# Semaphore thresholds of the RMS-norm statistics between TensorE and ScalarE in the hybrid S5, dilated-attention and conv-FFN kernel

A Trainium2 kernel in raw Bass, reviewed for correctness before it was run.

## The reference

~~~python
import math
import jax, jax.numpy as jnp
from jax import lax
import numpy as np
D_MODEL = 1024
BATCH = 1
SEQ = 1024
DEPTH = 1
SSM_GROUP = 16
SSM_STATE = 64
SSM_WIDTH = D_MODEL // 2
SSM_GROUPS = SSM_WIDTH // SSM_GROUP
HEAD_DIM = 64
ATTN_PATTERNS = ((128, 1), (512, 4), (2048, 16))
N_PATTERNS = len(ATTN_PATTERNS)
HEADS_PER_PATTERN = (D_MODEL // 2) // HEAD_DIM
N_ATTN_HEADS = N_PATTERNS * HEADS_PER_PATTERN
ATTN_WIDTH = N_ATTN_HEADS * HEAD_DIM
ATTN_OUT = HEADS_PER_PATTERN * HEAD_DIM
BLOCK = 128
N_IN = SSM_WIDTH + 3 * ATTN_WIDTH + 2 * D_MODEL
D_FF = 2816
CONV_WIDTH = 3
EPS = 1e-6
kernel_name = "hybrid_s5_dilated_attn_convffn"
def rmsnorm(t, g):
    tf = t.astype(jnp.float32)
    return tf * lax.rsqrt(jnp.mean(tf * tf, axis=-1, keepdims=True) + EPS) * g.astype(jnp.float32)
def alibi_slopes():
    i = np.arange(1, N_ATTN_HEADS + 1, dtype=np.float32)
    s = np.exp2(-8.0 * i / N_ATTN_HEADS).astype(np.float32)
    return jnp.asarray(s.reshape(HEADS_PER_PATTERN, N_PATTERNS).T)
def s5_scan(u, lam_re, lam_im, log_dt, b_re, b_im, c_re, c_im, d_skip):
    bsz, l, _ = u.shape
    u = u.astype(jnp.float32).reshape(bsz, l, SSM_GROUPS, SSM_GROUP)
    dt = jnp.exp(log_dt.astype(jnp.float32))[:, None]
    lr = lam_re.astype(jnp.float32)
    li = lam_im.astype(jnp.float32)
    mag = jnp.exp(lr * dt)
    ar = mag * jnp.cos(li * dt)
    ai = mag * jnp.sin(li * dt)
    den = lr * lr + li * li
    cr = ((ar - 1.0) * lr + ai * li) / den
    ci = (ai * lr - (ar - 1.0) * li) / den
    br = b_re.astype(jnp.float32)
    bi = b_im.astype(jnp.float32)
    bbar_re = cr[..., None] * br - ci[..., None] * bi
    bbar_im = cr[..., None] * bi + ci[..., None] * br
    bu_re = jnp.einsum('blgc,gpc->lbgp', u, bbar_re)
    bu_im = jnp.einsum('blgc,gpc->lbgp', u, bbar_im)
    a_re = jnp.broadcast_to(ar, (l, 1, SSM_GROUPS, SSM_STATE))
    a_im = jnp.broadcast_to(ai, (l, 1, SSM_GROUPS, SSM_STATE))
    def combine(e1, e2):
        a1r, a1i, b1r, b1i = e1
        a2r, a2i, b2r, b2i = e2
        return (a2r * a1r - a2i * a1i,
                a2r * a1i + a2i * a1r,
                a2r * b1r - a2i * b1i + b2r,
                a2r * b1i + a2i * b1r + b2i)
    _, _, x_re, x_im = lax.associative_scan(combine, (a_re, a_im, bu_re, bu_im), axis=0)
    y = (jnp.einsum('gcp,lbgp->blgc', c_re.astype(jnp.float32), x_re)
         - jnp.einsum('gcp,lbgp->blgc', c_im.astype(jnp.float32), x_im))
    return y.reshape(bsz, l, SSM_WIDTH) + d_skip.astype(jnp.float32) * u.reshape(bsz, l, SSM_WIDTH)
def dilated_window_attention(q, k, v, slopes, window, dilation):
    b, l, h, dh = q.shape
    n = l // dilation
    reach = window // dilation
    nb = -(-n // BLOCK)
    n_pad = nb * BLOCK
    def strided(t):
        t = t.reshape(b, n, dilation, h, dh).transpose(0, 2, 1, 3, 4)
        t = jnp.pad(t, ((0, 0), (0, 0), (0, n_pad - n), (0, 0), (0, 0)))
        return t.reshape(b, dilation, nb, BLOCK, h, dh)
    def with_prev(t):
        prev = jnp.pad(t, ((0, 0), (0, 0), (1, 0), (0, 0), (0, 0), (0, 0)))[:, :, :-1]
        return jnp.concatenate([prev, t], axis=3)
    qb = strided(q)
    kc = with_prev(strided(k))
    vc = with_prev(strided(v)).astype(jnp.float32)
    s = jnp.einsum('brnqhd,brnkhd->brnhqk', qb, kc).astype(jnp.float32)
    qi = jnp.arange(BLOCK)[:, None]
    ki = jnp.arange(2 * BLOCK)[None, :]
    delta = qi + BLOCK - ki
    key_idx = jnp.arange(nb)[:, None] * BLOCK - BLOCK + jnp.arange(2 * BLOCK)[None, :]
    valid = ((delta >= 0) & (delta <= reach))[None] & (key_idx >= 0)[:, None, :]
    bias = -slopes.astype(jnp.float32)[:, None, None] * (delta * dilation).astype(jnp.float32)[None]
    s = jnp.where(valid[None, None, :, None], s + bias[None, None, None], -jnp.inf)
    m = jnp.max(s, axis=-1, keepdims=True)
    p = jnp.exp(s - m)
    den = jnp.sum(p, axis=-1, keepdims=True)
    o = jnp.einsum('brnhqk,brnkhd->brnqhd', p, vc) / jnp.swapaxes(den, 3, 4)
    lse = jnp.swapaxes((m + jnp.log(den))[..., 0], 3, 4)
    o = o.reshape(b, dilation, n_pad, h, dh)[:, :, :n].transpose(0, 2, 1, 3, 4).reshape(b, l, h, dh)
    lse = lse.reshape(b, dilation, n_pad, h)[:, :, :n].transpose(0, 2, 1, 3).reshape(b, l, h)
    return o, lse
def causal_dwconv(t, w, bias):
    f = t.shape[-1]
    y = lax.conv_general_dilated(
        t.astype(jnp.float32), w.astype(jnp.float32)[:, None, :],
        window_strides=(1,), padding=[(w.shape[0] - 1, 0)],
        dimension_numbers=('NWC', 'WIO', 'NWC'), feature_group_count=f)
    return y + bias.astype(jnp.float32)
def setup_inputs(seed: int = 0) -> dict:
    key = jax.random.key(seed)
    ks = jax.random.split(key, 24)
    f32 = jnp.float32
    def nrm(k, shape, scale):
        return jax.random.normal(k, shape, f32) * scale
    gp = (DEPTH, SSM_GROUPS, SSM_STATE)
    return {
        'x': nrm(ks[0], (BATCH, SEQ, D_MODEL), 1.0),
        'norm_mix_g': 1.0 + nrm(ks[1], (DEPTH, D_MODEL), 0.02),
        'w_in': nrm(ks[2], (DEPTH, D_MODEL, N_IN), D_MODEL ** -0.5),
        'ssm_lambda_re': -0.5 * jnp.exp(nrm(ks[3], gp, 0.05)),
        'ssm_lambda_im': jnp.broadcast_to(jnp.pi * jnp.arange(SSM_STATE, dtype=f32), gp) + nrm(ks[4], gp, 0.01),
        'ssm_log_dt': jax.random.uniform(ks[5], (DEPTH, SSM_GROUPS), f32, math.log(1e-3), math.log(1e-1)),
        'ssm_b_re': nrm(ks[6], (DEPTH, SSM_GROUPS, SSM_STATE, SSM_GROUP), (2 * SSM_GROUP) ** -0.5),
        'ssm_b_im': nrm(ks[7], (DEPTH, SSM_GROUPS, SSM_STATE, SSM_GROUP), (2 * SSM_GROUP) ** -0.5),
        'ssm_c_re': nrm(ks[8], (DEPTH, SSM_GROUPS, SSM_GROUP, SSM_STATE), SSM_STATE ** -0.5),
        'ssm_c_im': nrm(ks[9], (DEPTH, SSM_GROUPS, SSM_GROUP, SSM_STATE), SSM_STATE ** -0.5),
        'ssm_d': nrm(ks[10], (DEPTH, SSM_WIDTH), 1.0),
        'glu_w_val': nrm(ks[11], (DEPTH, SSM_WIDTH, D_MODEL), SSM_WIDTH ** -0.5),
        'glu_w_gate': nrm(ks[12], (DEPTH, SSM_WIDTH, D_MODEL), SSM_WIDTH ** -0.5),
        'q_norm_g': 1.0 + nrm(ks[13], (DEPTH, HEAD_DIM), 0.02),
        'k_norm_g': 1.0 + nrm(ks[14], (DEPTH, HEAD_DIM), 0.02),
        'w_attn_up': nrm(ks[15], (DEPTH, ATTN_OUT, D_MODEL), ATTN_OUT ** -0.5),
        'w_out': nrm(ks[16], (DEPTH, D_MODEL, D_MODEL), D_MODEL ** -0.5),
        'norm_ffn_g': 1.0 + nrm(ks[17], (DEPTH, D_MODEL), 0.02),
        'ffn_w_gate': nrm(ks[18], (DEPTH, D_MODEL, D_FF), D_MODEL ** -0.5),
        'ffn_w_up': nrm(ks[19], (DEPTH, D_MODEL, D_FF), D_MODEL ** -0.5),
        'ffn_conv_w': nrm(ks[20], (DEPTH, CONV_WIDTH, D_FF), CONV_WIDTH ** -0.5),
        'ffn_conv_b': nrm(ks[21], (DEPTH, D_FF), 0.01),
        'ffn_w_down': nrm(ks[22], (DEPTH, D_FF, D_MODEL), D_FF ** -0.5),
    }
def reference(x, norm_mix_g, w_in, ssm_lambda_re, ssm_lambda_im, ssm_log_dt, ssm_b_re, ssm_b_im,
              ssm_c_re, ssm_c_im, ssm_d, glu_w_val, glu_w_gate, q_norm_g, k_norm_g, w_attn_up,
              w_out, norm_ffn_g, ffn_w_gate, ffn_w_up, ffn_conv_w, ffn_conv_b, ffn_w_down):
    b, l, _ = x.shape
    slopes = alibi_slopes()
    scale = HEAD_DIM ** -0.5
    for i in range(DEPTH):
        hmix = rmsnorm(x, norm_mix_g[i])
        proj = hmix @ w_in[i].astype(jnp.float32)
        o1 = SSM_WIDTH
        o2 = o1 + 3 * ATTN_WIDTH
        u_ssm = proj[..., :o1]
        qkv = proj[..., o1:o2].reshape(b, l, 3, N_PATTERNS, HEADS_PER_PATTERN, HEAD_DIM)
        gate_a = jax.nn.sigmoid(proj[..., o2:o2 + D_MODEL])
        gate_b = jax.nn.sigmoid(proj[..., o2 + D_MODEL:])
        y_ssm = jax.nn.gelu(s5_scan(u_ssm, ssm_lambda_re[i], ssm_lambda_im[i], ssm_log_dt[i],
                                    ssm_b_re[i], ssm_b_im[i], ssm_c_re[i], ssm_c_im[i], ssm_d[i]),
                            approximate=False)
        y_a = (y_ssm @ glu_w_val[i].astype(jnp.float32)) * jax.nn.sigmoid(y_ssm @ glu_w_gate[i].astype(jnp.float32))
        q = rmsnorm(qkv[:, :, 0], q_norm_g[i]) * scale
        k = rmsnorm(qkv[:, :, 1], k_norm_g[i])
        v = qkv[:, :, 2]
        outs = []
        lses = []
        for g, (window, dilation) in enumerate(ATTN_PATTERNS):
            o_g, lse_g = dilated_window_attention(q[:, :, g], k[:, :, g], v[:, :, g], slopes[g], window, dilation)
            outs.append(o_g)
            lses.append(lse_g)
        wgt = jax.nn.softmax(jnp.stack(lses, axis=0), axis=0)
        o_attn = jnp.sum(wgt[..., None] * jnp.stack(outs, axis=0), axis=0).reshape(b, l, ATTN_OUT)
        y_b = o_attn @ w_attn_up[i].astype(jnp.float32)
        mixed = (gate_a * y_a + gate_b * y_b) @ w_out[i].astype(jnp.float32)
        x = (x.astype(jnp.float32) + mixed).astype(x.dtype)
        hf = rmsnorm(x, norm_ffn_g[i])
        g_pre = causal_dwconv(hf @ ffn_w_gate[i].astype(jnp.float32), ffn_conv_w[i], ffn_conv_b[i])
        ff = (jax.nn.gelu(g_pre, approximate=False) * (hf @ ffn_w_up[i].astype(jnp.float32))) @ ffn_w_down[i].astype(jnp.float32)
        x = (x.astype(jnp.float32) + ff).astype(x.dtype)
    return x
_drawn_inputs = setup_inputs
def setup_inputs(seed=0):
    import zlib
    import numpy as np
    out = dict(_drawn_inputs(seed))
    spreads = {}
    factors = {'norm_mix_g': 6.747,
     'ssm_lambda_re': 8.0,
     'ssm_lambda_im': 2.804,
     'ssm_log_dt': 2.904,
     'ssm_b_re': 3.929,
     'ssm_b_im': 3.977,
     'ssm_c_re': 3.93,
     'ssm_c_im': 4.009,
     'q_norm_g': 8.0,
     'k_norm_g': 8.0,
     'norm_ffn_g': 3.701,
     'ffn_conv_b': 8.0}
    for name, (base, spread) in spreads.items():
        noise = np.random.default_rng([zlib.crc32(name.encode()), seed]).standard_normal(out[name].shape)
        drawn = base * np.exp(spread * noise) if base else spread * noise
        out[name] = __import__('jax').numpy.asarray(drawn.astype(out[name].dtype))
    for name, factor in factors.items():
        out[name] = (out[name] * factor).astype(out[name].dtype)
    return out
~~~

## The kernel before

This version deadlocked:

~~~text
DeadlockException: Deadlock detected!
simulate(): machine quiescent with 63 timeline(s) still parked — deadlock:
  core 0 I-1150: parked on SemWait { wait: SyncWait { sync_type: semaphore, id: 102, ant_name: Some("hi_done"), wait_mode: sem_ge_reg, wait_value: None, wait_reg: Some("Pool_tmp_1147") }, receive_overhead_ns: 35 }
  core 0 I-1152: parked on DeviceAcquire { device: Engine { engine: Pool, component: WAIT_STAGE }, role: OTHER, parts: DeviceParts { mask: 65535, mode: 0 } }
  core 0 I-4366: parked on DeviceAcquire { device: Engine { engine: PE, component: WAIT_STAGE }, role: OTHER, parts: DeviceParts { mask: 65535, mode: 0 } }
  core 0 I-4366: parked on SemWait { wait: SyncWait { sync_type: semaphore, id: 198, ant_name: Some("h_lo"), wait_mode: sem_ge_imm, wait_value: Some(9), wait_reg: None }, receive_overhead_ns: 29 }
  core 0 I-4367: parked on DeviceAcquire { device: Engine { engine: PE, component: WAIT_STAGE }, role: OTHER, parts: DeviceParts { mask: 65535, mode: 0 } }
  core 0 I-4368: parked on DeviceAcquire { device: Engine { engine: PE, component: WAIT_STAGE }, role: OTHER, parts: DeviceParts { mask: 65535, mode: 0 } }
  core 0 I-4369: parked on DeviceAcquire { device: Engine { engine: PE, component: WAIT_STAGE }, role: OTHER, parts: DeviceParts { mask: 65535, mode: 0 } }
  core 0 I-4370: parked on DeviceAcquire { device: Engine { engine: PE, component: WAIT_STAGE }, role: OTHER, parts: DeviceParts { mask: 65535, mode: 0 } }
[cut]
~~~

Parts that the change does not touch are left out, as marked.

~~~python
from contextlib import ExitStack
import numpy as np
import concourse.bass as bass
from concourse import mybir
F32 = mybir.dt.float32
F32R = mybir.dt.float32r
ALU = mybir.AluOpType
ACT = mybir.ActivationFunctionType
P = 128
T = 1024
D = 1024
KC = D // P
HT = 512
DH = 64
HEADS = 8
HP = HEADS // 2
DIL = (1, 4, 16)
NPAT = len(DIL)
REACH = 128
NEG = -1e30
EPS = 1e-6
SSM_W = 512
NGROUP = 32
GC = 16
NST = 64
CH = 8
NCH = T // CH
GB = 8
FF = 2816
NF = FF // P
EXP_LN_SET = 6
# ... lines 32 to 47 left out
def bass_hybrid_block(nc, xT, wblocks, wup, masks, consts, gmix, gffn, gqk, lam, bmat, cmat, dsk, cw, smallc, out):
    ctx = ExitStack()
    with ctx:
        def sem(name):
            return ctx.enter_context(nc.semaphore(name))
        def tensors(stack):
            return lambda name, shape, dt=F32: stack.enter_context(nc.sbuf_tensor(name, shape, dt))
        u_scr = nc.dram_tensor("u_scr", [SSM_W, T], F32).ap()
        y_scr = nc.dram_tensor("y_scr", [SSM_W, T], F32).ap()
        o_scr = nc.dram_tensor("o_scr", [HP, P, T], F32).ap()
        zb_scr = nc.dram_tensor("zb_scr", [KC, P, T], F32).ap()
        x1_scr = nc.dram_tensor("x1_scr", [KC, P, T], F32).ap()
        rt_scr = nc.dram_tensor("rt_scr", [P, 2, NGROUP, NCH + 1], F32).ap()
# ... lines 61 to 175 left out
        bank = [ctx.enter_context(nc.psum_tensor(f"bank{i}", [P, HT], F32)) for i in range(8)]
# ... lines 177 to 181 left out
        dve_c, act_c, pool_c, waits = sem("dve_c"), sem("act_c"), sem("pool_c"), sem("waits")
        xsq_done, xss_used, rs_done, ssx_done = sem("xsq_done"), sem("xss_used"), sem("rs_done"), sem("ssx_done")
        prep_a, prep_b, h_done = sem("prep_a"), sem("prep_b"), sem("h_done")
        rt_ready = sem("rt_ready")
# ... lines 186 to 216 left out
        def natural(ap, g, h):
            dil = DIL[g]
            v = ap.rearrange("p (i r) -> p r i", r=dil)
            return half(ap, h).rearrange("p (r i) -> p r i", r=1) if dil == 1 else v[:, h * dil // 2:(h + 1) * dil // 2, :]
        def split2(ap, g):
            dil = DIL[g]
            return ap.rearrange("p (r i) -> p r i", r=1 if dil == 1 else dil // 2)
        def keys(g, s):
            return 0 if (g == 0 and s > 0) or (g == 1 and s % 2) else P
        def stage_a(eng, slot, ublock, enter=None, leave=None):
            ublock(0, 0)
# ... lines 228 to 244 left out
        def _(sp_):
# ... lines 246 to 294 left out
            def e1(it, first=False, last=False):
# ... lines 296 to 302 left out
                if not last:
                    load(b + 4, wblocks[B_E1 + 2 * it + 2], 0)
                    load(b + 5, wup[2 * it + 2], 1, HT)
                else:
                    load(b + 4, wblocks[48], 0)
                    load(b + 5, wblocks[49], 1)
# ... lines 309 to 351 left out
        def _(pool):
# ... lines 353 to 360 left out
            def slot(n, g, b, a, ag, hp):
                par0 = {0: 1, 1: 0, 2: 1}.get(g)
                for j in range(12):
# ... lines 364 to 366 left out
                    if n is not None and j in (3, 5, 7, 9):
                        gi = (j - 3) // 2
                        pool.wait_ge(rn_done, 4 * n + gi + 1)
                        pool.wait_ge(pev, 2 * (b + gi // 2) + gi % 2 + 1)
                        dst = by_residue((qn if gi < 2 else kn)[g][:, :], g, gi % 2)
                        src = rn[:, gi % 2, :].rearrange("p (i r) -> p i r", r=DIL[g])
                        pool.tensor_tensor(dst, dst, src, ALU.mult).then_inc(nrm_done, 1)
# ... lines 374 to 470 left out
        def _(pe):
# ... lines 472 to 491 left out
            for k in range(KC):
                pe.wait_ge(xsq_done, k + 1)
                sqk = (sq, rn)[k % 2]
                for h in range(2):
                    m_ = nc.tensor.matmul(bank[h][:], ones, sqk[:, h, :], start=k == 0, stop=k == KC - 1)
                m_.then_inc(ssx_done, 1)
            def ublock(hp, n):
                ready(n)
# ... lines 500 to 506 left out
            def slot(n, g, b, a, ag, hp):
                par0 = {0: 1, 1: 0, 2: 1}.get(g)
                for j in range(12):
# ... lines 510 to 521 left out
                    if a is not None:
                        if j in (0, 1):
                            if j == 0:
                                pe.wait_ge(m_read, 2 * a + 1)
                                pe.wait_ge(ln_done, 4 * a + 4)
                                pe.wait_ge(pev, vgroups(ag, hp))
                            else:
                                pe.wait_ge(vev_done, 2 * a + 1)
                            for c in range(4):
                                last = nc.tensor.transpose(b_nb[:, c * P:(c + 1) * P], vt[:, (4 * j + c) * P:(4 * j + c + 1) * P], ident)
                            last.then_inc(vt_done, 1)
                        if j < 8:
                            s0 = keys(ag, j)
                            if j == 0:
                                pe.wait_ge(nrm_done, 4 * a + 4)
                            else:
                                pe.wait_ge(smx_done, 8 * a + j)
                            for x in range(2):
# ... lines 540 to 543 left out
                        if 2 <= j < 10:
                            s_ = j - 2
                            pe.wait_ge(exp_done, 8 * a + s_ + 1)
                            if s_ == 0:
                                pe.wait_ge(d_read, 2 * a + 1)
                            else:
                                pe.wait_ge(tev, 8 * a + s_)
                            for x in range(2):
                                for kb in range(keys(ag, s_) // P, 2):
                                    c = (2 * x + kb) * P
                                    last = nc.tensor.transpose(b_t[:, c:c + P], sp[:, s_ % 4, x, kb * P:(kb + 1) * P], ident)
                            last.then_inc(t_done, 1)
                        if 3 <= j < 11:
                            s_ = j - 3
                            if s_ == 0:
                                pe.wait_ge(vev_done, 2 * a + 2)
                            pe.wait_ge(tev, 8 * a + s_ + 1)
                            k0 = keys(ag, s_) // P
                            for x in range(2):
                                r = slice(DH * x, DH * (x + 1))
                                for kb in range(k0, 2):
                                    c = (2 * x + kb) * P
                                    last = nc.tensor.matmul(b_o[s_ // 4][r, (s_ % 4) * P:(s_ % 4 + 1) * P], vv[ag][:, s_ - 1 + kb, r],
                                                            ptr[:, s_ % 2, c:c + P], start=kb == k0, stop=kb == 1)
                            last.then_inc(pv_done, 1)
                    if n is not None and j in (2, 4, 6, 8):
                        gi = (j - 2) // 2
                        pe.wait_ge(sq_done, 4 * n + gi + 1)
                        if gi == 0:
                            if a is not None:
                                pe.wait_ge(vev_done, 2 * a + 2)
                        else:
                            pe.wait_ge(ln_done, 4 * n + gi)
                        nc.tensor.matmul(b_nb[:], blk_ones, sq[:, gi % 2, :], start=True, stop=True).then_inc(ss_done, 1)
                    if a is not None and j in (9, 11):
                        h = (j - 9) // 2
                        pe.wait_ge(stat_done, 2 * a + h + 1)
                        if h:
                            pe.wait_ge(m_read, 2 * a + 2)
                        elif n is not None:
                            pe.wait_ge(ln_done, 4 * n + 4)
                        for s_ in range(4):
                            last = nc.tensor.transpose(b_nb[:, s_ * P:(s_ + 1) * P], stat[h][:, s_ * P:(s_ + 1) * P], ident)
                        last.then_inc(mt_done, 1)
                    if a is not None and j in (10, 11):
                        h = j - 10
                        if h:
                            pe.wait_ge(d_read, 2 * a + 2)
                        else:
                            pe.wait_ge(tev, 8 * a + 8)
                        for s_ in range(4):
                            last = nc.tensor.transpose(b_t[:, s_ * P:(s_ + 1) * P], stat[h][:, HT + s_ * P:HT + (s_ + 1) * P], ident)
                        last.then_inc(dt_done, 1)
            def vgroups(ag, hp):
                return 20 * hp + {0: 8, 1: 14, 2: 20}[ag]
            stage_a(pe, slot, ublock)
            def e1(it, first=False):
                for step in range(12):
                    p, q = step // 6, step % 6
                    m = 2 * it + p
                    n = B_E1 + 4 * it + 2 * p
                    if q == 0:
                        ready(n)
                    if q == 4:
                        ready(n + 1)
                        if first and p == 0:
                            pe.wait_ge(osplit, HP)
                    if q < 4:
                        h, part = q // 2, q % 2
                        if part == 0:
                            pe.wait_ge(sg_done, 2 * m + h + 1)
                        last = mm3(bank[h][:], 0, cols, range(4 * part, 4 * part + 4), hhi, hlo, h, part == 0, part == 1)
                        if part:
                            last.then_inc(groups, 1)
                    else:
                        h = q - 4
                        pe.wait_ge(zb_done, 2 * m + h + 1)
                        mm3(bank[2 + h][:], 1, cols, range(HP), ohi, olo, h, True, True).then_inc(groups, 1)
                    if step == 0:
                        pe.wait_ge(tb_done, it + 1)
                        if not first:
                            pe.wait_ge(y_ev, 2 * it)
                        for sub in range(2):
                            for q4 in range(4):
                                gl = 4 * sub + q4
                                last = nc.tensor.transpose(bank[4 + sub][:, q4 * P:(q4 + 1) * P], tb[:, gl].rearrange("p n c -> p (n c)"), ident)
                            last.then_inc(tr_done, 1)
                        pe.wait_ge(gt_done, it + 1)
                        for sub in range(2):
                            for q4 in range(4):
                                gl = 4 * sub + q4
                                last = nc.tensor.matmul(bank[6 + sub][0:GC, q4 * P:(q4 + 1) * P], tb[:, gl, 0, :],
                                                        gg[:, gl, 0:CH].rearrange("p n c -> p (n c)"), start=True, stop=True)
                        last.then_inc(kt_done, 1)
                    if step == 3:
                        pe.wait_ge(w1_done, 2 * it + 2)
                        pe.wait_ge(kt_ev, it + 1)
                        pe.wait_ge(u_in, 16 * CH * (it + 1))
                        for sub in range(2):
                            for q4 in range(4):
                                gl = 4 * sub + q4
                                nc.tensor.matmul(bank[4 + 2 * sub][:, q4 * P:(q4 + 1) * P], w1[:, gl], uu[:, gl], start=True, stop=True)
                                last = nc.tensor.matmul(bank[5 + 2 * sub][:, q4 * P:(q4 + 1) * P], w1p[:, gl], uu[:, gl], start=True, stop=True)
                            last.then_inc(v_done, 1)
                    if step == 8:
                        pe.wait_ge(state_done, it + 1)
                        pe.wait_ge(m_in, 16 * CH * (it + 1))
                        pe.wait_ge(gp_done, it + 1)
                        for sub in range(2):
                            for q4 in range(4):
                                gl = 4 * sub + q4
                                ps = bank[4 + sub][:, q4 * P:(q4 + 1) * P]
                                nc.tensor.matmul(ps, mm_[:, gl], uu[:, gl], start=True, stop=False)
                                nc.tensor.matmul(ps, gg[:, gl, 1:].rearrange("p n c -> p (n c)"), ww[:, gl], start=False, stop=False)
                                last = nc.tensor.matmul(ps, gp[:, gl].rearrange("p n c -> p (n c)"), wt[:, gl], start=False, stop=True)
                            last.then_inc(y_done, 1)
            pe.wait_ge(d_read, 2 * 12 + 1)
            e1(0, first=True)
            with pe.Fori(1, 3) as it:
                e1(it)
            e1(3)
            with pe.Fori(0, KC) as m:
                n = B_E2 + 2 * m
                ready(n)
                for h in range(2):
                    pe.wait_ge(sga_done, 2 * m + h + 1)
                    mm3(bank[h][:], 0, cols, range(KC), hhi, hlo, h, True, True).then_inc(groups, 1)
                ready(n + 1)
                pe.wait_ge(ysplit, HP)
                for w in range(2):
                    for h in range(2):
                        pe.wait_ge(t2_done, 2 * m + h + 1)
                        mm3(bank[2 + 2 * w + h][:], 1, lambda k: (4 * w + k) * P, range(HP), yhi, ylo, h, True, True).then_inc(groups, 1)
            def out_block(m2, p):
                ready(B_F + 2 * m2 + p)
                for h in range(2):
                    pe.wait_ge(x1_done, 4 * m2 + 2 * p + h + 1)
                    mm3(bank[2 * p + h][:], p, cols, range(KC), hhi, hlo, h, True, True).then_inc(groups, 1)
            ready(B_F)
            by_chunk(zs_lo, 0, [(bank[h], 0, h) for h in range(2)])
            out_block(0, 1)
            with pe.Fori(1, KC // 2) as m2:
                for p in range(2):
                    out_block(m2, p)
            pe.wait_ge(acc_done, KC - 2)
            for h in range(2):
                nc.tensor.matmul(bank[4 + h][:], ones, half(ssq[:], h), start=True, stop=False)
            for h in range(2):
                pe.wait_ge(xsq_done, KC + 2 * KC - 1 + h)
                nc.tensor.matmul(bank[4 + h][:], ones, half(sqb1[:, 1, :], h), start=False, stop=True).then_inc(ssx_done, 1)
            def ffn_pair(f2, p):
                n = B_G + 4 * f2 + 2 * p
                for w in range(2):
                    ready(n + w)
                    for h in range(2):
                        pe.wait_ge((gcopy, ff_done)[w], 4 * f2 + 2 * p + h + 1)
                        mm3(bank[4 * p + 2 * w + h][:], w, cols, range(KC), hhi, hlo, h, True, True).then_inc(groups, 1)
            ready(B_G + 1)
            by_chunk(h_lo, KC, [(bank[2 * w + h], w, h) for w in range(2) for h in range(2)])
            ffn_pair(0, 1)
            with pe.Fori(1, NF // 2) as f2:
                for p in range(2):
                    ffn_pair(f2, p)
            def down(idx, par, start=False, stop=False, free=None):
                ready(B_D + idx)
                for c in range(2):
                    pe.wait_ge(fs_lo, 2 * idx + c + 1)
                    for m in range(4):
                        for h in range(2):
                            if free and c == 0:
                                pe.wait_ge(out_ready, 2 * m + h + 1)
                            last = mm3(bank[2 * m + h][:], par, lambda k: c * HT + m * P, [c], fhi, flo, h,
                                       start and c == 0, stop and c == 1)
                    last.then_inc((down_used, groups)[c], 1)
            pe.wait_ge(ff_done, 2 * NF + 4)
            for mh in range(2):
                i0 = 11 * mh
                down(i0, mh, start=True, free=mh)
                with pe.Fori(0, 4) as j:
                    for q in range(2):
                        down(i0 + 1 + 2 * j + q, (mh + 1 + q) % 2)
                down(i0 + 9, (mh + 1) % 2)
                down(i0 + 10, mh, stop=True)
        @block.scalar
        def _(act):
            def exp_ln_set():
                act.add_instruction(mybir.InstLoadActFuncSet(
                    name=nc.get_next_instruction_name(), engine=act.engine, act_func_set_id=EXP_LN_SET))
            chain = Chain(act, act_c)
            exp_ln_set()
            act.wait_ge(lam_in, 16)
            act.activation(pr[:, 0], lam_s[:, 2], ACT.Exp).then_inc(prep_a, 1)
            act.wait_ge(prep_b, 1)
            for n in range(1, 9):
                act.activation(mg[:, n], pr[:, 1], ACT.Exp, scale=float(n))
            act.activation(pr[:, 6], pr[:, 4], ACT.Sin)
            act.activation(pr[:, 7], pr[:, 5], ACT.Sin).then_inc(prep_a, 1)
            exp_ln_set()
            def norm(which, rs, b0, hxb):
                for h in range(2):
                    act.wait_ge(ssx_done, KC + (2 + h if which else 0))
                    chain.link(act.activation(half(rs[:], h), bank[b0 + h][:], ACT.Ln, scale=1.0 / D, bias=epsc))
                    act.activation(half(rs[:], h), half(rs[:], h), ACT.Exp, scale=-0.5).then_inc(rs_done, 1)
                for k in range(KC):
                    act.wait_ge(hx_done, KC * which + k + 1)
                    act.activation(hhi[:, k, :], hxb[k % 2], ACT.Copy).then_inc(hhi_done, 1)
            act.wait_ge(const_in, 16 * 7)
            for k in range(KC):
                act.wait_ge(x_in[k], 16)
                if k >= 2:
                    act.wait_ge(ssx_done, k - 1)
                act.activation((sq, rn)[k % 2][:].rearrange("p a t -> p (a t)"), x0[:, k, :], ACT.Square).then_inc(xsq_done, 1)
            norm(0, rs0, 0, [hx[:], utmp[:].rearrange("p j k -> p (j k)")])
            def ublock(hp, n):
                pass
            def slot(n, g, b, a, ag, hp):
                for j in range(12):
                    if n is not None and j % 2 and j < 8:
                        gi = j // 2
                        act.wait_ge(groups, 2 * (b + gi // 2) + gi % 2 + 1)
                        if gi >= 2:
                            act.wait_ge(ss_done, 4 * n + gi - 1)
                        act.activation(sq[:, gi % 2, :], b_proj[gi % 2][:], ACT.Square).then_inc(sq_done, 1)
                    if a is not None and 2 <= j < 10:
                        s_ = j - 2
                        act.wait_ge(t_done, 8 * a + s_ + 1)
                        src, dst = (x.rearrange("p (h q) -> p h q", h=2)[:, :, keys(ag, s_):] for x in (b_t[:], ptr[:, s_ % 2, :]))
                        act.activation(dst, src, ACT.Copy).then_inc(tev, 1)
                    if n is not None and j in (2, 4, 6, 8):
                        gi = (j - 2) // 2
                        act.wait_ge(ss_done, 4 * n + gi + 1)
                        if not isinstance(n, int) or n or gi >= 2:
                            act.wait_ge(nrm_done, 4 * n + gi - 1)
                        act.activation(rn[:, gi % 2, :], b_nb[:], ACT.Ln, scale=1.0 / DH, bias=epsc).then_inc(ln_done, 1)
                        act.wait_ge(ln_done, 4 * n + gi + 1)
                        act.activation(rn[:, gi % 2, :], rn[:, gi % 2, :], ACT.Exp, scale=-0.5).then_inc(rn_done, 1)
                    if a is not None and j < 8:
                        act.wait_ge(smx_done, 8 * a + j + 1)
                        s0 = keys(ag, j)
                        for x in range(2):
                            last = act.activation(sp[:, j % 4, x, s0:], sp[:, j % 4, x, s0:], ACT.Exp,
                                                  bias=negm[:, j, x:x + 1], accum_out=den[:, j, x:x + 1])
                        last.then_inc(exp_done, 1)
                    if a is not None and j == 8 and not isinstance(hp, int):
                        act.dma_start(mask[ag][:], masks[ag, hp + 1]).then_inc(mask_in[ag], 16)
                    if a is not None and ag and j >= 10:
                        h = j - 10
                        act.wait_ge(m_read, 2 * a + h + 2)
                        act.activation(ab[:], ab[:], ACT.Exp).then_inc(ab_exp, 1)
            stage_a(act, slot, ublock)
            def e1(it, first=False):
                if not first:
                    act.wait_ge(y_out, 16 * CH * it)
                for sub in range(2):
                    act.wait_ge(tr_done, 2 * it + sub + 1)
                    v = bank[4 + sub][:].rearrange("p (g s) -> p g s", s=P)
                    r = slice(4 * sub, 4 * sub + 4)
                    act.activation(w1[:, r], v, ACT.Copy)
                    act.activation(w1p[:, r, 0:NST], v[:, :, NST:], ACT.Copy)
                    act.activation(w1p[:, r, NST:], v[:, :, 0:NST], ACT.Copy, scale=-1.0).then_inc(w1_done, 1)
                act.wait_ge(kt_done, it + 1)
                act.activation(kt[:, 0:4], bank[6][0:GC, :].rearrange("p (g s) -> p g s", s=P), ACT.Copy)
                act.activation(kt[:, 4:8], bank[7][0:GC, :].rearrange("p (g s) -> p g s", s=P), ACT.Copy).then_inc(kt_ev, 1)
                act.wait_ge(kt_ev, it + 1)
                for n in range(CH):
                    j = CH - 1 - n
                    act.dma_start(mm_[GC * n:GC * (n + 1), :, GC * j:], kt[:, :, 0:P - GC * j]).then_inc(m_in, 16)
                for p in range(2):
                    m = 2 * it + p
                    for h in range(2):
                        act.wait_ge(groups, 2 * (B_E1 + 4 * it + 2 * p) + h + 1)
                        act.wait_ge(zb_done, 2 * m + h + 1)
                        act.activation(sg[:, h, :], bank[h][:], ACT.Sigmoid).then_inc(sg_done, 1)
                    if p == 1:
                        for sub in range(2):
                            act.wait_ge(y_done, 2 * it + sub + 1)
                            act.activation(w1p[:, 4 * sub:4 * sub + 4], bank[4 + sub][:].rearrange("p (g s) -> p g s", s=P),
                                           ACT.Copy).then_inc(y_ev, 1)
                        act.wait_ge(y_ev, 2 * it + 2)
                        for i in range(CH):
                            act.dma_start(y_scr.rearrange("(b g c) (i k) -> i b c g k", g=GB, c=GC, k=NCH)[i, it],
                                          w1p[GC * i:GC * (i + 1)]).then_inc(y_out, 16)
            act.sem_inc(sg_done, 2)
            e1(0, first=True)
            with act.Fori(1, 3) as it:
                e1(it)
            e1(3)
            act.sem_inc(sga_done, 2)
            for q in range(HP):
                act.wait_ge(ydu, q + 1)
                if q:
                    act.wait_ge(ysplit, q)
                act.activation(zb2[:].rearrange("p (k i) -> p i k", i=CH), yu[:, 0, :].rearrange("p (i k) -> p i k", i=CH),
                               ACT.Gelu).then_inc(yg_done, 1)
            def z_hi(k):
                act.wait_ge(z_done, 2 * k + 4)
                act.activation(hhi[:, k, :], zt[:, k, :], ACT.Copy).then_inc(zs_hi, 1)
            def e2(m, last=False):
                for h in range(2):
                    act.wait_ge(groups, G_E2 + 6 * m + h + 1)
                    act.wait_ge(z_done, 2 * m + h + 1)
                    act.activation(sg2[:, h, :], bank[h][:], ACT.Sigmoid).then_inc(sga_done, 1)
                if last:
                    for k in range(KC - 1):
                        z_hi(k)
                for h in range(2):
                    act.wait_ge(groups, G_E2 + 6 * m + 4 + h + 1)
                    act.wait_ge(t2_done, 2 * m + h + 1)
                    act.activation(sg2[:, 2 + h, :], bank[4 + h][:], ACT.Sigmoid).then_inc(sgt_done, 1)
            with act.Fori(0, KC - 1) as m:
                e2(m)
            e2(KC - 1, last=True)
            z_hi(KC - 1)
            exp_ln_set()
            for k in range(KC):
                for h in range(2):
                    act.wait_ge(x1_done, 2 * k + h + 1 + 4)
                    if k >= 3 and h == 0:
                        act.wait_ge(acc_done, k - 2)
                    act.activation(half((sqb1[:, k % 2, :] if k else ssq[:]), h), half(x1[:, k, :], h), ACT.Square).then_inc(xsq_done, 1)
            norm(1, rs1, 4, [sqb1[:, 0, :], hx1[:]])
            act.wait_ge(pad_done, 1)
            act.sem_inc(gcopy, 4)
            with act.Fori(0, NF // 2) as f2:
                for p in range(2):
                    f = 2 * f2 + p
                    for h in range(2):
                        act.wait_ge(groups, G_G + 8 * f2 + 4 * p + h + 1)
                        act.activation(gbuf[:, p, 2 + h * HT:2 + (h + 1) * HT], bank[4 * p + h][:], ACT.Copy).then_inc(gcopy, 1)
                    act.wait_ge(cv_done, f + 1)
                    act.activation(cv[:], cv[:], ACT.Gelu).then_inc(gelu_done, 1)
            for mh in range(2):
                for m in range(4):
                    act.wait_ge(out_ready, 8 * mh + 2 * m + 2)
                    act.dma_start(out[4 * mh + m], osb[:, m, :]).then_inc(out_done, 16)
            act.wait_ge(out_done, 16 * KC)
        @block.vector
        def _(dve):
            V = nc.vector
            chain = Chain(dve, dve_c)
            link = chain.link
            TT = V.tensor_tensor
            def hi(n, par, cols=1024, need=None):
                dve.wait_ge(loaded[par], 16 * ring_use(n, par))
                if need is not None:
                    dve.wait_ge(groups, need)
                V.tensor_copy(whi[par][:, 0:cols], raw[par][:, 0:cols]).then_inc(hi_done, 1)
            def ring_use(n, par):
                if isinstance(n, int):
                    return n // 2 + 1
                return (n - par) // 2 + 1
            dve.sem_inc(m_read, 1)
            dve.sem_inc(d_read, 1)
            dve.sem_inc(zb_done, 2)
            dve.sem_inc(t2_done, 2)
            dve.sem_inc(x1_done, 4)
            dve.sem_inc(ff_done, 4)
            dve.wait_ge(lam_in, 16)
            dve.wait_ge(prep_a, 1)
            dve.wait_ge(const_in, 16 * 7)
            lr, li, dt_ = lam_s[:, 0], lam_s[:, 1], pr[:, 0]
            two_pi = 2.0 * np.pi
            c1 = 6.28125
            c2 = float(np.float32(two_pi - c1))
            big = 1.5 * 2.0 ** 23
            link(TT(pr[:, 1], lr, dt_, ALU.mult))
            link(TT(pr[:, 2], li, dt_, ALU.mult))
            link(V.tensor_scalar(pr[:, 3], pr[:, 2], 1.0 / two_pi, big, ALU.mult, ALU.add))
            link(V.tensor_scalar(pr[:, 3], pr[:, 3], -big, None, ALU.add))
            link(V.scalar_tensor_tensor(pr[:, 4], pr[:, 3], -c1, pr[:, 2], ALU.mult, ALU.add))
            link(V.scalar_tensor_tensor(pr[:, 4], pr[:, 3], -c2, pr[:, 4], ALU.mult, ALU.add))
            link(V.tensor_scalar(pr[:, 4], pr[:, 4], 3.1415925, -3.1415925, ALU.min, ALU.max))
            V.tensor_scalar(pr[:, 5], pr[:, 4], 0.5, None, ALU.mult).then_inc(prep_b, 1)
            V.memset(er[:, 0], 1.0)
            link(V.memset(ei[:, 0], 0.0))
            dve.wait_ge(prep_a, 2)
            link(TT(pr[:, 8], pr[:, 7], pr[:, 7], ALU.mult))
            link(V.tensor_scalar(er[:, 1], pr[:, 8], -2.0, 1.0, ALU.mult, ALU.add))
            link(V.tensor_copy(ei[:, 1], pr[:, 6]))
            def cmul(dr, di, ar, ai, br, bi, tmp):
                link(TT(dr, ar, br, ALU.mult))
                link(TT(tmp, ai, bi, ALU.mult))
                link(TT(dr, dr, tmp, ALU.subtract))
                link(TT(di, ai, br, ALU.mult))
                link(TT(tmp, ar, bi, ALU.mult))
                link(TT(di, di, tmp, ALU.add))
            for m in (1, 2, 4):
                b = [x[:, m:m + 1].broadcast_to([P, m, NGROUP]) for x in (er, ei)]
                cmul(er[:, m + 1:2 * m + 1], ei[:, m + 1:2 * m + 1], er[:, 1:m + 1], ei[:, 1:m + 1], *b, pr[:, 8:8 + m])
            V.memset(rtc[:, :, 0], 1.0)
            V.memset(rts[:, :, 0], 0.0)
            V.tensor_copy(rtc[:, :, 1], er[:, 8])
            link(V.tensor_copy(rts[:, :, 1], ei[:, 8]))
            for x in (er, ei):
                link(TT(x[:, 1:], x[:, 1:], mg[:, 1:], ALU.mult))
            V.tensor_copy(mag8[:], mg[:, 8])
            link(TT(pr[:, 8], lr, lr, ALU.mult))
            link(TT(pr[:, 9], li, li, ALU.mult))
            link(TT(pr[:, 8], pr[:, 8], pr[:, 9], ALU.add))
            link(V.reciprocal(pr[:, 8], pr[:, 8]))
            link(V.tensor_scalar(pr[:, 9], er[:, 1], -1.0, None, ALU.add))
# ... lines 945 to 960 left out
            link(V.tensor_scalar(gq[:, 0:1], gq[:, 0:1], DH ** -0.5, None, ALU.mult))
            def norm(which, src, gcol, rs, hxb):
                dve.wait_ge(rs_done, 2 * which + 2)
                def low(k):
                    dve.wait_ge(hhi_done, KC * which + k + 1)
                    TT(hlo[:, k, :], hxb[k % 2], hhi[:, k, :].bitcast(F32), ALU.subtract).then_inc(h_lo, 1)
                for k in range(KC):
                    if k >= 2:
                        low(k - 2)
                        dve.wait_ge(h_lo, KC * which + k - 1)
                    V.scalar_tensor_tensor(hxb[k % 2], src[:, k, :], gcol[:, k:k + 1], rs[:], ALU.mult, ALU.mult).then_inc(hx_done, 1)
                low(KC - 2)
# ... lines 973 to 987 left out
            def ublock(hp, n):
                hi(n + 1, 1, need=2 * n if not isinstance(n, int) or n else None)
                for h in range(2):
                    dve.wait_ge(groups, 2 * n + h + 1)
# ... lines 992 to 1026 left out
            def slot(n, g, b, a, ag, hp):
                par0 = {0: 1, 1: 0, 2: 1}.get(g)
                for j in range(12):
# ... lines 1030 to 1048 left out
                    if n is not None and j % 2:
# ... lines 1050 to 1055 left out
                        if gi < 4:
                            V.tensor_scalar(by_residue(dst[:, :], g, gi % 2), src, gq[:, gi // 2:gi // 2 + 1], None, ALU.mult).then_inc(pev, 1)
                        else:
                            V.tensor_copy(by_residue(dst[:, :], g, gi % 2), src).then_inc(pev, 1)
                    if a is None and rot:
# ... lines 1061 to 1226 left out
def kernel(**inputs):
# ... lines 1228 to 1261 left out
    arrays = {
# ... lines 1263 to 1269 left out
        "gqk": np.stack([np.tile(a[x][0], 2) for x in ("q_norm_g", "k_norm_g")], axis=1),
# ... lines 1271 to 1280 left out
    for name, v in arrays.items():
        v = np.ascontiguousarray(v)
        feed[f"in_{name}"] = v
        aps.append(nc.dram_tensor(f"in_{name}", v.shape, F32, kind="ExternalInput").ap())
    aps.append(nc.dram_tensor("out_t", (KC, P, T), F32, kind="ExternalOutput").ap())
# ... lines 1286 to 1289 left out
~~~

## The change

Both RMS norms get their sum of squares from ones-matrix matmuls into PSUM, and ScalarE turns the result into a reciprocal root with Ln and Exp. The change sets the `ssx_done` value that ScalarE awaits for each 512-token half of the second norm. Each half is to start as soon as its own closing matmul has finished, so that the FFN's normalised input can follow.

~~~diff
--- before.py
+++ after.py
@@ -740,9 +740,9 @@
             act.activation(pr[:, 7], pr[:, 5], ACT.Sin).then_inc(prep_a, 1)
             exp_ln_set()
             def norm(which, rs, b0, hxb):
                 for h in range(2):
-                    act.wait_ge(ssx_done, KC + (2 + h if which else 0))
+                    act.wait_ge(ssx_done, KC + (1 + h if which else 0))
                     chain.link(act.activation(half(rs[:], h), bank[b0 + h][:], ACT.Ln, scale=1.0 / D, bias=epsc))
                     act.activation(half(rs[:], h), half(rs[:], h), ACT.Exp, scale=-0.5).then_inc(rs_done, 1)
                 for k in range(KC):
                     act.wait_ge(hx_done, KC * which + k + 1)
~~~

## The check

The check is the build for the chip, then a run in the instruction-level simulator with its race detector on. The run must end, and the outputs must be finite and agree with the reference within bounds. The ways it can end:

A. it passes
B. a data race: two accesses to the same memory (SBUF, PSUM or DRAM) that nothing orders, a PSUM bank conflict among them
C. a semaphore race: a wait that different increments can meet, or an increment or clear that is not ordered with a wait and can change what the wait sees
D. deadlock or hang: instructions wait on each other for ever, whether the build finds the cycle, the simulator stops, or the run times out
E. NaN or inf turns up in an output or on the way
F. wrong values: finite, but they differ from the reference by more than the check allows
G. a read of memory that was never written or still holds another tile's data, or an access out of bounds
H. the build refuses the kernel: no space, an operand or instruction that the hardware rules do not allow, or a check of the builder such as low-precision accumulation
I. the chip stops the program with an error

## The review, before the run

**Count of `ssx_done`.** The first norm's loop runs `m_.then_inc(ssx_done, 1)` once per `k`, on the second half's matmul, so it gives KC = 8. The second norm increments once per half, on the matmuls with `start=False, stop=True`, which gives 9 and 10. No other visible line raises it.

The old waits were 10 and 11, and 11 could never come. ScalarE then never gave the fourth `rs_done`, VectorE stayed at `dve.wait_ge(rs_done, 2 * which + 2)`, and TensorE stayed at `h_lo` >= 9. That last wait is in the report. The new waits are 9 and 10, exactly the two increments. The first norm still waits for 8.

**Is 9 enough for half 0?** Both `start=True, stop=False` matmuls are issued first, then half 0's closing matmul, then half 1's. At 9, bank 4 is complete. Half 1's closing matmul may still write bank 5 while ScalarE reads bank 4, and these are different banks. The skill's PSUM page puts collisions and `first_mm` clearing within one bank, so neither half disturbs the other.

**Inputs of the statistic.**
- `xsq_done` gets 8, then 16 more. The last chunk's halves are 23 and 24, and `KC + 2 * KC - 1 + h` gives 23 and 24.
- Chunk 0 goes to `ssq`, chunks 1 to 6 are accumulated, and `acc_done` >= 6 covers them. Chunk 7 sits in `sqb1[:, 1]`, which TensorE reads directly.
- Reuse of `sqb1`: chunk `k` waits for `acc_done` >= `k - 2`, the accumulation of the chunk in the same slot two steps earlier.

**After the statistic.**
- `rs1`: Ln to Exp goes through `chain.link`; VectorE waits for all four `rs_done`.
- `sqb1[:, 0]` becomes a hidden-state buffer after chunk 6 has been accumulated. TensorE's remaining read is of slot 1.
- `hhi` and `hlo` are overwritten only after `ssx_done`, which follows every out-projection matmul in TensorE's order.
- `low(k - 2)` waits for `hhi_done`, so a buffer is rewritten only after ScalarE has read it.
- Banks 4 and 5 are next written by `ffn_pair(0, 1)`. The presets of `gcopy` and `ff_done` would allow that early, but the preceding `by_chunk(h_lo, KC, ...)` needs `h_lo`, which needs both `rs_done` increments and so both bank reads.

**The stretch the old run never reached.**
- FFN groups: four per block, and ScalarE awaits the first two of each. Presets of 4 cover blocks 0 and 1; from block 2 on, the wait requires the block two earlier to have been drained.
- `gbuf[:, p]` is rewritten after `cv_done` of the earlier block. `cv` is handed on by `gelu_done`.
- `ff_done` ends at 4 + 2·22 = 48, equal to `2 * NF + 4`.
- Down projection: the second half's first block awaits `out_ready` per bank.
- Output: eight DMAs of 16 give 128, equal to `16 * KC`.

**Numerics.** The change only moves a wait. Mean, epsilon and the -0.5 exponent are as before, and the sum includes all eight chunks.

**Least trust.** The VectorE and Pool code for the FFN and down stages is left out, as is `by_chunk`. The old run stopped before this code finished, so a second miscount or an unordered reuse of `cv`, `fhi`/`flo` or `osb` could still lie there. The report's Pool wait on `hi_done` fits a VectorE stalled in the norm and needs no second cause.

Chances: A 0.76, B 0.07, C 0.02, D 0.06, E 0.01, F 0.05, G 0.02, H 0.005, I 0.005.

Forecast: A.

## The result

The version passed the check.

## Why

**The counts.** The first norm's loop ends each `k` with `m_.then_inc(ssx_done, 1)`, so `ssx_done` stands at KC = 8. The second norm adds one per half on the matmul with `start=False, stop=True`, giving 9 and 10. The new line `KC + (1 + h if which else 0)` waits for 8 in the first norm and for 9 and 10 in the second.

**What the earlier run decides.** Before the change the second norm's waits were 10 and 11. On TensorE both closing increments stand before `by_chunk(h_lo, KC, ...)`, and no visible later line raises `ssx_done`. On ScalarE the wait for 11 stands before the second half's `rs_done` increment.

So ScalarE had half 0 done at 10 and stopped at 11, with `rs_done` at 3. VectorE stood at `dve.wait_ge(rs_done, 2 * which + 2)`, which asks for 4. TensorE, past its closing matmuls, needed the ninth `h_lo`, which VectorE produces only after that wait. The report shows the TensorE wait: `h_lo` with `wait_value: Some(9)`. The diff alters only this constant, and the new version ran to its end.

**Half 0 may start at 9.** The increment hangs on the closing matmul itself, so bank 4 is complete. Half 1's closing matmul may still be writing bank 5 while ScalarE reads bank 4. The two are different banks, and the race detector raised nothing. The old threshold of 10 waited for both halves, so this overlap is new.

**The operands.** `xsq_done` reaches 8 + 16 = 24, and `KC + 2 * KC - 1 + h` asks for 23 and 24, the two halves of the last chunk. The opening matmuls wait for `acc_done` at 6 before they read `ssq`.

**Reuse of `sqb1`.** From chunk 3 on, ScalarE waits for `acc_done` at `k - 2`. When `sqb1[:, 0, :]` turns into a hidden-state buffer, TensorE's statistic reads only slot 1.

**Reuse of banks 4 and 5.** They are next written by `ffn_pair(0, 1)`, which waits for `gcopy` at 3 and 4. Those values come from `act.sem_inc(gcopy, 4)`, which ScalarE reaches after `norm(1, ...)`, behind its `hx_done` waits. VectorE gives those only once `rs_done` is 4, so both bank reads are over.

**Slips that would break it.** By the code, `KC + h` would make half 0 wait for 8. The first norm has already left that value, so nothing would order Ln after bank 4's closing matmul: a race (not run). Waiting for 10 in both halves should also end, with half 0 starting later (not run). `2 + h` is the slip that was run, and it deadlocked.

**Not settled.** The report is cut, and none of its printed lines shows ScalarE at `ssx_done`; that step rests on the count. The bodies of `by_chunk` and of the FFN stages on VectorE and Pool are among the lines left out; for them there is only the pass. The numerical margin is not shown.

## On a chip

By the Trainium skill's page "PSUM — Partial Sum Buffer", an increment attached to a matmul fires on its completion, and accesses to different banks ran clean on trn2, so the thresholds 9 and 10 and the overlap of banks 4 and 5 should carry over. No chip run is shown. Left open are the accuracy of the Ln and Exp tables, which the skill's ScalarE page says is not fp32-exact, and the timing of every other overlap.

## The review in hindsight

The forecast was right. The deciding step was to count `ssx_done` from the increments: 8 from the first norm, then 9 and 10. The review set these against both the old waits and the new ones, and then followed the missing increment through `rs_done` to the `h_lo` wait in the report. It also asked whether 9 was enough and not merely reachable, and answered with the order of the matmuls and the separate banks.

One step is loose: "The presets of `gcopy` and `ff_done` would allow that early". For banks 4 and 5 only `gcopy` matters. Its preset, `act.sem_inc(gcopy, 4)`, stands after `norm(1, rs1, 4, ...)` on ScalarE, behind the `hx_done` waits, so it could not have come early. The conclusion stands by either route.

## What to carry to other kernels

When a semaphore carries on from one phase to the next, write down its value after every increment and set each wait against that list. A threshold above the last value hangs, as the earlier run did; a threshold equal to the value left by the previous phase does not wait for any work of the new phase.
When a lowered threshold lets a consumer start earlier, look at what the producer may still be writing at that moment. For PSUM, check that it is in another bank, or at least another quadrant of the same bank.
